# A change to a kernel

A Trainium2 kernel in raw Bass for eight cores. Each change is traced through the code before it is run; then its result is given, and at the end why.

## The inputs

From the reference program:

~~~python
D_MODEL = 4096
BATCH = 4
SEQ = 2048
DEPTH = 1
SGU_WIDTH = D_MODEL
SGU_GROUPS = 16
SGU_GROUP_DIM = SGU_WIDTH // SGU_GROUPS
CHUNK = 128
DIFF_HEADS = 16
DIFF_HEAD_DIM = D_MODEL // (2 * DIFF_HEADS)
DIFF_V_DIM = 2 * DIFF_HEAD_DIM
DIFF_QK_WIDTH = DIFF_HEADS * 2 * DIFF_HEAD_DIM
DIFF_WIDTH = DIFF_HEADS * DIFF_V_DIM
Q_BLOCK = 128
D_FF = 11008
CONV_WIDTH = 3
EPS = 1e-6
NEG_INF = -1e30
IN_SPLITS = (SGU_WIDTH, SGU_WIDTH, DIFF_QK_WIDTH, DIFF_QK_WIDTH, DIFF_WIDTH, SGU_WIDTH, DIFF_WIDTH)
IN_WIDTH = sum(IN_SPLITS)
kernel_name = "hybrid_sgu_diffattn_convffn_adaln"
def setup_inputs(seed: int = 0) -> dict:
    key = jax.random.key(seed)
    ks = jax.random.split(key, 24)
    L, D, F = DEPTH, D_MODEL, D_FF
    nrm = lambda k, shape, s: jax.random.normal(k, shape, jnp.float32) * s
    return {
        "x": nrm(ks[0], (BATCH, SEQ, D), 1.0),
        "c": nrm(ks[1], (BATCH, D), 1.0),
        "w_ada": nrm(ks[2], (L, D, 6 * D), 0.5 * D ** -0.5),
        "b_ada": nrm(ks[3], (L, 6 * D), 0.02),
        "norm1_g": 1.0 + nrm(ks[4], (L, D), 0.02),
        "norm2_g": 1.0 + nrm(ks[5], (L, D), 0.02),
        "w_in": nrm(ks[6], (L, D, IN_WIDTH), D ** -0.5),
        "sgu_norm_g": 1.0 + nrm(ks[7], (L, SGU_WIDTH), 0.02),
        "w_spatial": nrm(ks[8], (L, SGU_GROUPS, CHUNK, CHUNK), CHUNK ** -0.5),
        "b_spatial": 1.0 + nrm(ks[9], (L, SGU_GROUPS, CHUNK), 0.02),
        "q_norm_g": 1.0 + nrm(ks[10], (L, DIFF_HEAD_DIM), 0.02),
        "k_norm_g": 1.0 + nrm(ks[11], (L, DIFF_HEAD_DIM), 0.02),
        "lambda_q1": nrm(ks[12], (L, DIFF_HEAD_DIM), 0.1),
        "lambda_k1": nrm(ks[13], (L, DIFF_HEAD_DIM), 0.1),
        "lambda_q2": nrm(ks[14], (L, DIFF_HEAD_DIM), 0.1),
        "lambda_k2": nrm(ks[15], (L, DIFF_HEAD_DIM), 0.1),
        "subln_g": 1.0 + nrm(ks[16], (L, DIFF_V_DIM), 0.02),
        "w_out": nrm(ks[17], (L, D, D), D ** -0.5),
        "w_ff_up": nrm(ks[18], (L, D, 2 * F), D ** -0.5),
        "conv_w": nrm(ks[19], (L, CONV_WIDTH, 2 * F), CONV_WIDTH ** -0.5),
        "conv_b": nrm(ks[20], (L, 2 * F), 0.02),
        "w_ff_down": nrm(ks[21], (L, F, D), F ** -0.5),
    }
~~~

## The kernel

This version passes the check below. Parts that the changes do not touch are left out, as marked.

~~~python
# ... lines 1 to 4 stand in the diff
import concourse.mybir as mybir
from concourse.bass_utils import run_bass_kernel_spmd
F32 = mybir.dt.float32
BF16 = mybir.dt.bfloat16
I32 = mybir.dt.int32
AF = mybir.ActivationFunctionType
ALU = mybir.AluOpType
AX = mybir.AxisListType
EPS = 1e-6
# ... lines 14 to 18 left out
def even_tiles(n, mx):
    k = -(-n // mx)
    out, t = [], 0
    for i in range(k):
        w = n // k + (1 if i < n % k else 0)
        out.append((t, w))
        t += w
    return out
class Cfg:
    def __init__(self, D=4096, H=16, S=2048, F=11008, B=4, CUT=1128):
        self.D, self.H, self.S, self.F, self.B, self.CUT = D, H, S, F, B, CUT
        self.FC, self.FFC = D // 128, F // 128
        self.BASE = CUT // 128 * 128
        assert D == 256 * H and CUT % 2 == 0 and CUT > self.BASE
# ... lines 33 to 37 left out
        for name, w in [("ali", self.NALI), ("subg", 256), ("cT", self.FC), ("bada", 6 * self.FC), ("n1g", self.FC), ("n2g", self.FC),
                        ("sgug", self.FC), ("qg", 1), ("kg", 1), ("lam", 4), ("eps", 1),
                        ("convw", 3 * 2 * self.FFC), ("convb", 2 * self.FFC)]:
            o[name] = (n, w)
            n += w
        self.coff, self.NCST = o, n
class Role:
    def __init__(self, c, half):
# ... lines 46 to 58 left out
        for b in range(self.nlb):
            s, e = max(b * 128, self.qo), min(b * 128 + 128, self.lt)
            self.qblocks.append((self.lb0 + b, s - b * 128, e - s, s - self.qo))
# ... lines 62 to 70 left out
class SemPool:
    def __init__(self, nc, stack):
        self.nc, self.stack, self.h = nc, stack, []
    def get(self, i):
        while len(self.h) <= i:
            self.h.append(self.stack.enter_context(self.nc.semaphore(f"s{len(self.h)}")))
        return self.h[i]
class Buf:
    __slots__ = ("name", "last_w", "readers", "over")
    def __init__(self, name, over=()):
        self.name, self.last_w, self.readers, self.over = name, None, {}, list(over)
class Op:
    __slots__ = ("eng", "fns", "deps", "sem", "val", "needs_sig", "is_dma", "idx")
class Prog:
# ... lines 85 to 94 left out
    def op(self, eng, fns, reads=(), writes=(), dsem=None, deps=(), acc=False):
        if callable(fns):
            fns = [fns]
        o = Op()
        o.eng, o.fns, o.is_dma = eng, fns, dsem is not None
        o.sem = o.val = None
        o.needs_sig = False
        o.idx = self.nops
        self.nops += 1
        dd = {id(d): d for d in deps if d is not None}
        for b in reads:
            if b.last_w is not None:
                dd[id(b.last_w)] = b.last_w
        for b in writes:
            for ob in b.over:
                if ob.last_w is not None:
                    dd[id(ob.last_w)] = ob.last_w
                for r in ob.readers.values():
                    dd[id(r)] = r
            b.over = []
            if b.last_w is not None and not (acc and b.last_w.eng == eng and not b.last_w.is_dma):
                dd[id(b.last_w)] = b.last_w
            for r in b.readers.values():
                dd[id(r)] = r
        o.deps = list(dd.values())
        for d in o.deps:
            d.needs_sig = True
        key = ("dma", o.idx) if o.is_dma else eng
        for b in reads:
            b.readers[key] = o
        for b in writes:
            b.last_w = o
            b.readers = {}
        if o.is_dma:
            o.sem = dsem
            dsem.count += 16 * len(fns)
            o.val = dsem.count
            o.needs_sig = True
        self.q[eng].append(o)
        return o
# ... lines 135 to 169 left out
class Arena:
    def __init__(self, ap, lo, hi):
        self.ap, self.top, self.hi = ap, lo, hi
    def alloc(self, shape, dt):
        n = 1
        for s in shape[1:]:
            n *= s
        words = n if dt != BF16 else (n + 1) // 2
        off = self.top
        self.top += words
        assert self.top <= self.hi, f"arena overflow {self.top} > {self.hi}"
        v = self.ap[:, off:off + words]
        if dt != F32:
            v = v.bitcast(dt)[:, 0:n]
        if len(shape) == 3:
            v = v.rearrange("p (a b) -> p a b", a=shape[1])
        elif len(shape) == 4:
            v = v.rearrange("p (a b c) -> p a b c", a=shape[1], b=shape[2])
        return v
class Ring:
    def __init__(self, P, A, name, n, shape, dt, dma=False, over=(), views=None):
# ... lines 191 to 198 left out
class Front:
    def __init__(self, X, dst, Bd, src, tiles, A, nx):
        c, P = X.c, X.P
        self.X, self.dst, self.Bd, self.src, self.tiles, self.FC = X, dst, Bd, src, tiles, c.FC
# ... lines 203 to 206 left out
        self.acc = A.alloc([128, n], F32)
# ... lines 208 to 223 left out
    def raw(self, ti, fc):
        X, P = self.X, self.X.P
# ... lines 226 to 230 left out
        av = self.acc[:, a:a + w]
        if fc == 0:
            P.op("act", lambda e: e.activation(out=av, in_=xv, func=AF.Square), reads=[xb], writes=[self.Bacc[ti]])
        else:
# ... lines 235 to 237 left out
            P.op("dve", lambda e: e.tensor_tensor(out=av, in0=av, in1=qv, op=ALU.add), reads=[self.sq.b[q]], writes=[self.Bacc[ti]])
        if fc == self.FC - 1:
            X.later(3000, lambda: self.roots(ti), [("rs", ti)])
    def roots(self, ti):
        X, P = self.X, self.X.P
        assert X.cur == LNEXP
        a, w = self.tiles[ti]
        D = X.c.D
        bk = X.bank()
        blocks = [(b, min(128, a + w - b)) for b in range(a, a + w, 128)]
        for i, (b, m) in enumerate(blocks):
            self.token_sum(ti, b, m, self.X.ps[0:m, bk * 512 + 2 * i:bk * 512 + 2 * i + 2], bk)
        full = [x for x in blocks if x[1] == 128]
        for bs in ([full] if full else []) + [[x] for x in blocks if x[1] < 128]:
            i, m = blocks.index(bs[0]), bs[0][1]
            src = X.ps[0:m, bk * 512 + 2 * i:bk * 512 + 2 * (i + len(bs))].rearrange("p (a b) -> p a b", b=2)[:, :, 0:1]
            self.invert(src, self.rsT[0:m, bs[0][0] // 128:bs[0][0] // 128 + len(bs)].rearrange("p (a b) -> p a b", b=1), m, bk, self.BrsT[ti])
        bk2 = X.bank()
        o = X.ps[:, bk2 * 512:bk2 * 512 + w]
        P.op("pe", lambda e: e.matmul(o, lhsT=X.ones_f, rhs=self.acc[:, a:a + w], start=True, stop=True), reads=[self.Bacc[ti], X.Bones], writes=[X.Bps[bk2]])
        self.invert(o, self.rsb[:, a:a + w], 128, bk2, self.Brsb[ti])
    def token_sum(self, ti, b, m, o, bk):
        X = self.X
        X.P.op("pe", lambda e: e.matmul(o, lhsT=self.acc[:, b:b + m], rhs=X.ones_f[:, 0:2], start=True, stop=True), reads=[self.Bacc[ti], X.Bones], writes=[X.Bps[bk]], acc=True)
    def invert(self, src, dst, m, bk, B):
        X, P = self.X, self.X.P
        P.op("act", lambda e: e.activation(out=dst, in_=src, func=AF.Ln, bias=X.cc("eps")[0:m, :], scale=1.0 / X.c.D), reads=[X.Bps[bk], X.Bcst], writes=[B])
# ... lines 265 to 269 left out
    def final(self, ti, fc):
        X, P = self.X, self.X.P
# ... lines 272 to 275 left out
        P.op("dve", lambda e: e.scalar_tensor_tensor(out=xv, in0=xv, scalar=X.s1c[:, fc:fc + 1], in1=self.rsb[:, a:a + w], op0=ALU.mult, op1=ALU.mult),
             reads=[self.Brsb[ti], X.Bs1], writes=[xb])
        P.op("act", lambda e: e.activation(out=self.dst[:, fc, a:a + w], in_=xv, func=AF.Identity, bias=X.modT[:, fc:fc + 1], scale=1.0),
             reads=[xb, X.Bmod[0]], writes=[self.Bd[ti]], acc=True)
# ... lines 280 to 283 left out
class Ctx:
    def __init__(self, c, r, P, T, arena, AW, ps):
        self.c, self.r, self.P, self.T, self.arena, self.AW, self.ps = c, r, P, T, arena, AW, ps
        self.Bps = [Buf(f"ps{i}") for i in range(8)]
        self.clk = 0.0
        self.delayed = []
        self.pend = set()
        self.bg = None
        self.bg_every = 1e9
        self.bg_last = 0.0
# ... lines 294 to 299 stand in the diff
        while True:
            due = [d for d in self.delayed if d[0] <= self.clk]
            if not due:
                break
            d = min(due, key=lambda x: (x[0], x[1]))
            self.delayed.remove(d)
            self.done(d)
# ... lines 307 to 312 stand in the diff
        except StopIteration:
            self.bg = None
    def bg_set(self, gen, every):
        self.bg_drain()
        self.bg, self.bg_every, self.bg_last = gen, every, self.clk
    def bg_drain(self):
        while self.bg is not None:
            self.bg_step()
            self.clk_idle(300)
# ... lines 322 to 325 left out
    def later(self, ns, fn, keys):
        self.pend |= set(keys)
        self.delayed.append((self.clk + ns, len(self.delayed) + self.P.nops * 1000, fn, frozenset(keys)))
    def done(self, d):
        d[2]()
        for k in d[3]:
            if k[0] == "ps":
# ... lines 333 to 339 left out
    def force(self, key):
        while key in self.pend:
            d = min(self.delayed, key=lambda x: (x[0], x[1]))
            self.delayed.remove(d)
            self.done(d)
    def take(self, ring):
        k = ring.next()
        self.force((id(ring), k))
        return k
    def flush(self):
        self.bg_drain()
        while self.delayed:
            self.clk = max(self.clk, min(d[0] for d in self.delayed))
            self.tick(0)
    def bank(self):
        free = [k for k in range(self.nbank) if k not in self.busy]
        ks = [k for k in free if ("ps", k) not in self.pend]
        if not ks:
            self.force(("ps", min(free, key=lambda x: self.bank_use[x])))
            return self.bank()
        k = min(ks, key=lambda x: self.bank_use[x])
        self.bank_use[k] = self.bank_i
        self.bank_i += 1
        return k
    def mm(self, bk, out, pairs, reads, ncols, sub=4):
        n = len(pairs)
        self.busy.add(bk)
        for s in range(0, n, sub):
            fns = [(lambda e, l=l, rr=rr, i=i: e.matmul(out, lhsT=l, rhs=rr, start=(i == 0), stop=(i == n - 1)))
                   for i, (l, rr) in list(enumerate(pairs))[s:s + sub]]
            self.P.op("pe", fns, reads=reads, writes=[self.Bps[bk]], acc=True)
# ... lines 371 to 373 left out
    def cc(self, name, i=0, w=1):
        o, _ = self.c.coff[name]
        return self.cst[:, o + i:o + i + w]
    def setup(self):
        c, r, P, T = self.c, self.r, self.P, self.T
        FC = c.FC
        AW = self.AW
        small = Arena(self.arena, 0, AW)
        self.modT = small.alloc([128, 6 * FC], F32); self.Bmod = [Buf(f"mod{i}") for i in range(6)]
        self.s1c = small.alloc([128, FC], F32); self.s2c = small.alloc([128, FC], F32)
        self.Bs1, self.Bs2 = Buf("s1"), Buf("s2")
# ... lines 385 to 391 stand in the diff
        self.WR0 = self.MID - WRW
        self.R2 = self.SMALL
        self.R1 = self.R2 + max(FC * r.lt // 2, 12288)
        mid = Arena(self.arena, self.MID, AW)
        self.cst = mid.alloc([128, c.NCST], F32); self.Bcst = Buf("cst")
        self.ones_f = mid.alloc([128, 128], F32); self.ones_b = mid.alloc([128, 128], BF16); self.Bones = Buf("ones")
        self.ident = mid.alloc([128, 128], BF16); self.tri = mid.alloc([128, 128], BF16); self.Bid = Buf("id")
        self.scb = mid.alloc([128, FC], BF16); self.Bsc = Buf("scb")
# ... lines 400 to 405 stand in the diff
                    lambda e: e.dma_start(out=self.tri, in_=T["msk"][:, 1, :])], writes=[self.Bid], dsem=idt)
        P.op("dve", lambda e: e.memset(self.ones_f, 1.0), writes=[self.Bones])
        P.op("dve", lambda e: e.memset(self.ones_b, 1.0), writes=[self.Bones])
# ... lines 409 to 414 stand in the diff
        P.op("pe", lambda e: e.matmul(self.ps[:, 0:2], lhsT=self.ones_f, rhs=self.lp, start=True, stop=True),
             reads=[self.Blam, self.Bones], writes=[self.Bps[0]])
        P.op("act", lambda e: e.activation(out=self.le, in_=self.ps[:, 0:2], func=AF.Exp), reads=[self.Bps[0]], writes=[self.Blam])
        P.op("dve", lambda e: e.tensor_tensor(out=self.lt_, in0=self.le[:, 1:2], in1=self.le[:, 0:1], op=ALU.subtract),
             reads=[self.Blam], writes=[self.Blam])
        P.op("dve", lambda e: e.tensor_scalar_add(out=self.neglam, in0=self.lt_, scalar1=-LAMBDA_INIT), reads=[self.Blam], writes=[self.Blam])
        P.op("dve", lambda e: e.tensor_scalar_add(out=self.omlam, in0=self.neglam, scalar1=1.0), reads=[self.Blam], writes=[self.Blam])
        P.op("dve", lambda e: e.tensor_scalar_mul(out=self.cc("subg", 0, 256), in0=self.cc("subg", 0, 256), scalar1=1.0 - LAMBDA_INIT),
             reads=[self.Bcst], writes=[self.Bcst])
        self.wr = Ring(P, None, "w", 3, None, BF16, dma=True,
                       views=[Arena(self.arena, self.WR0 + k * self.SW, self.MID).alloc([128, FC, 256], BF16) for k in range(3)])
# ... lines 426 to 429 left out
    def tab(self, name):
        if self.cur != name:
            self.force("norm")
            self.cur = name
            self.P.op("act", lambda e: e.preload_act_table_set(name))
    def w_issue(self, now):
        P = self.P
        while self.issued < len(self.stream):
            i = self.issued
# ... lines 439 to 444 stand in the diff
            self.issued += 1
    def w_run(self, units):
        self.stream = units
        self.slot_of, self.before = [], []
        used = [-1] * len(self.wr.v)
        for i, u in enumerate(units):
            k = min(range(u[2]) if isinstance(u[2], int) else u[2], key=lambda x: used[x])
            self.slot_of.append(k)
            self.before.append(used[k])
            used[k] = i + (u[5] if len(u) > 5 else 0)
        for i, u in enumerate(units):
            self.w_issue(i)
            if u[3] is not None:
                u[3]()
            u[1](self.wr.v[self.slot_of[i]], self.wr.b[self.slot_of[i]])
    def together(self, units, run):
        held = []
        def member(i, u):
            def consume(wv, wb):
                held.append((wv, wb))
                if i == len(units) - 1:
                    run(held)
            return (u[0], consume, u[2], u[3], u[4], len(units) - 1 - i)
        return [member(i, u) for i, u in enumerate(units)]
    def ada_unit(self, part, p):
        c, P = self.c, self.P
        FC = c.FC
        gi = part * (c.D // 256) + p
        def consume(wv, wb):
            bk = self.bank()
            o = self.ps[:, bk * 512:bk * 512 + 2]
            for l in range(2):
                self.mm(bk, o[:, l:l + 1], [(wv[:, kc, l * 128:(l + 1) * 128], self.scb[:, kc:kc + 1]) for kc in range(FC)],
                        [wb, self.Bsc], 1, sub=FC)
            j = part * FC + 2 * p
            P.op("dve", lambda e: e.tensor_tensor(out=self.modT[:, j:j + 2], in0=o, in1=self.cc("bada", j, 2), op=ALU.add),
                 reads=[self.Bps[bk], self.Bcst], writes=[self.Bmod[part]], acc=True)
            if part in (1, 4):
                dst, g, Bd = (self.s1c, "n1g", self.Bs1) if part == 1 else (self.s2c, "n2g", self.Bs2)
                P.op("dve", lambda e: e.scalar_tensor_tensor(out=dst[:, 2 * p:2 * p + 2], in0=self.modT[:, j:j + 2], scalar=1.0,
# ... lines 485 to 490 stand in the diff
        tw_max = max(w for _, w in tiles)
        rings = [Ring(P, Ax, f"xin{i}", min(24, (Ax.hi - Ax.top) // tw_max), [128, tw_max], F32, dma=True, over=ov)
                 for i, (Ax, ov) in enumerate([(AX1, over1), (AX2, over2)])]
        sq = Ring(P, A, "sq", 2, [128, tw_max], F32, over=over)
        acc = A.alloc([128, tw_max], F32); Bacc = Buf("acc", over)
        rs = [A.alloc([128, w], F32) for _, w in tiles]
        Brs = [Buf(f"rs{i}", over) for i in range(len(tiles))]
        def load(xin, ti, fc):
# ... lines 499 to 503 left out
        def one(ti, fc, xv, xb):
            w = tiles[ti][1]
            q = sq.next()
            tgt, Bt = (acc[:, 0:w], Bacc) if fc == 0 else (sq.v[q][:, 0:w], sq.b[q])
            P.op("act", lambda e: e.activation(out=tgt, in_=xv, func=AF.Square), reads=[xb], writes=[Bt])
            if fc:
                P.op("dve", lambda e: e.tensor_tensor(out=acc[:, 0:w], in0=acc[:, 0:w], in1=tgt, op=ALU.add), reads=[Bt], writes=[Bacc])
            if fc == FC - 1:
                bk = self.bank()
                o = self.ps[:, bk * 512:bk * 512 + w]
                P.op("pe", lambda e: e.matmul(o, lhsT=self.ones_f, rhs=acc[:, 0:w], start=True, stop=True),
                     reads=[Bacc, self.Bones], writes=[self.Bps[bk]])
                P.op("act", lambda e: e.activation(out=rs[ti], in_=o, func=AF.Ln, bias=self.cc("eps"), scale=1.0 / D),
                     reads=[self.Bps[bk], self.Bcst], writes=[Brs[ti]])
                P.op("act", lambda e: e.activation(out=rs[ti], in_=rs[ti], func=AF.Exp, scale=-0.5), writes=[Brs[ti]])
        def two(ti, fc, xv, xb):
            a, w = tiles[ti]
            P.op("dve", lambda e: e.scalar_tensor_tensor(out=xv, in0=xv, scalar=self.s1c[:, fc:fc + 1], in1=rs[ti],
                                                         op0=ALU.mult, op1=ALU.mult), reads=[Brs[ti], self.Bs1], writes=[xb])
            P.op("act", lambda e: e.activation(out=dst[:, fc, a:a + w], in_=xv, func=AF.Identity, bias=self.modT[:, fc:fc + 1], scale=1.0),
                 reads=[xb, self.Bmod[0]], writes=[Bd[ti]], acc=True)
        def steps(fn, xin):
            todo = [(ti, fc) for ti in range(len(tiles)) for fc in range(FC)]
            got = {}
            def step(i):
                for j in range(len(got), min(i + xin.n, len(todo))):
                    got[j] = load(xin, *todo[j])
                fn(todo[i][0], todo[i][1], *got[i])
            return [lambda i=i: step(i) for i in range(len(todo))]
# ... lines 533 to 538 left out
    def norm_epi(self, bk, o, w, gname, dst, Bdst, after=None, key=None):
        P = self.P
        sqb = self.sqb
        a = self.take(sqb)
        P.op("act", lambda e: e.activation(out=sqb.v[a][:, 0:w], in_=o, func=AF.Square), reads=[self.Bps[bk]], writes=[sqb.b[a]])
        def rest():
            assert self.cur == LNEXP
            xb = self.bank()
            xo = self.ps[:, xb * 512:xb * 512 + w]
            P.op("pe", lambda e: e.matmul(xo, lhsT=self.ones_b, rhs=sqb.v[a][:, 0:w], start=True, stop=True),
                 reads=[sqb.b[a], self.Bones], writes=[self.Bps[xb]])
            q = self.rq.next()
            rv = self.rq.v[q][:, 0:w]
            P.op("act", lambda e: e.activation(out=rv, in_=xo, func=AF.Ln, bias=self.cc("eps"), scale=1.0 / 128), reads=[self.Bps[xb], self.Bcst], writes=[self.rq.b[q]])
            P.op("act", lambda e: e.activation(out=rv, in_=rv, func=AF.Exp, scale=-0.5), writes=[self.rq.b[q]])
            P.op("dve", lambda e: e.scalar_tensor_tensor(out=dst, in0=o, scalar=self.cc(gname), in1=rv, op0=ALU.mult, op1=ALU.mult),
                 reads=[self.Bps[bk], self.rq.b[q], self.Bcst], writes=[Bdst], acc=True)
            if after:
                after()
        self.later(min(2500, 0.45 * self.c.FC * w / 2.4), rest, [("ps", bk), (id(sqb), a), "norm"] + ([key] if key else []))
    def gemm_f(self, wv, wb, hb, Bh, htiles, off, tiles, epi):
        for l in range(2):
            for (t0, w) in tiles:
                bk = self.bank()
                o = self.ps[:, bk * 512:bk * 512 + w]
                self.mm(bk, o, [(wv[:, kc, l * 128:(l + 1) * 128], hb[:, kc, off + t0:off + t0 + w]) for kc in range(self.c.FC)],
                        [wb] + self.tile_bufs(Bh, htiles, off + t0, w), w)
                epi(l, t0, w, bk, o)
    def gemm_t(self, wv, wb, hb, Bh, htiles, lt, epi, span=None):
        lo, hi = span or (0, lt)
        for b in range(lo // 128, -(-hi // 128)):
            m = min(128, lt - b * 128)
            bk = self.bank()
            o = self.ps[0:m, bk * 512:bk * 512 + 256]
            self.mm(bk, o, [(hb[:, kc, b * 128:b * 128 + m], wv[:, kc, :]) for kc in range(self.c.FC)],
                    [wb] + self.tile_bufs(Bh, htiles, b * 128, m), 256, sub=8)
            epi(b, m, bk, o)
    def mixer(self):
        c, r, P, T = self.c, self.r, self.P, self.T
        D, H, FC = c.D, c.H, c.FC
        W = lambda kind, h: T["w_in"][kind * (D // 256) + h]
        OU, OVA, OQ, OK, OVB, OGA, OGB = range(7)
# ... lines 581 to 590 stand in the diff
        Bvs = [[Buf(f"vcs{h}_{b}") for b in range(-(-r.lk // 128))] for h in range(H)]
        if r.half == 0:
            n0, hx, src = LT, hloc, T["x_loc"]
            AF1 = A1
        else:
            n0, src = r.ctx, T["x_ctx"]
            hx = A1.alloc([128, FC, n0], BF16)
            AF1 = Arena(self.arena, self.R2, self.R1)
        tiles0 = tiles_of(n0, 384)
        NT = len(tiles0)
        B0 = [Buf(f"h{i}") for i in range(NT)]
        fr = Front(self, hx, B0, src, tiles0, AF1, 12)
        st = Ring(P, A1, "st", 4 if r.half else 12, [128, 512 if r.half else 256], BF16, dma=True)
        for k in range(3, 5):
            self.wr.v.append(AF1.alloc([128, FC, 256], BF16))
            self.wr.b.append(Buf(f"w{k}"))
            self.wr.s.append(P.dsem(f"w{k}"))
        over1 = fr.bufs + st.b + self.wr.b[3:]
        blk = 256 / 2.4 + 2.5
        def scale_unit(p, u):
            def consume(wv, wb):
                u[1](wv, wb)
                for fc in range(2 * p, 2 * p + 2):
                    fr.raw(0, fc)
            return (u[0], consume, 5, None, 4)
        units = [scale_unit(p, u) for p, u in enumerate(scale)]
        def v_raw(h, wv, wb, span):
            def epi(b, m, bk, o):
                ti = b * 128 // 384
                self.force(("rs", ti))
                k = self.take(st)
                dv = st.v[k][0:m, 0:256]
                P.op("dve", lambda e: e.tensor_scalar_mul(out=dv, in0=o, scalar1=fr.rsT[0:m, b:b + 1]), reads=[self.Bps[bk], fr.BrsT[ti]], writes=[st.b[k]])
                P.op("sp", lambda e: e.dma_start(out=T["vc_s"][h][0:m, b, :], in_=dv), reads=[st.b[k]], writes=[Bvs[h][b]], dsem=st.s[k])
            self.gemm_t(wv, wb, hx, B0, tiles0, n0, epi, span)
        def v_first(held):
            for ti, (a, w) in enumerate(tiles0):
# ... lines 628 to 630 left out
                for h, (wv, wb) in enumerate(held):
                    v_raw(h, wv, wb, (a, a + w))
        def v_last(held):
            P.op("dve", lambda e: e.tensor_copy(out=self.shb, in_=self.modT[:, 0:FC]), reads=[self.Bmod[0]], writes=[self.Bshb])
            fr.again()
            for ti, (a, w) in enumerate(tiles0):
                for i, (wv, wb) in enumerate(held):
# ... lines 638 to 641 left out
        units += self.together([(W(OVB, h), None, 5, None, 4) for h in range(ng)], v_first)
        mid = [v_unit(h) for h in range(ng, H - ng)]
        left = [(u[0], u[1], 5, None, 4) for u in shift]
        for i, u in enumerate(mid):
            n = -(-len(left) // (len(mid) - i + 1))
            units += left[:n] + [u]
# ... lines 648 to 653 left out
        else:
# ... lines 655 to 672 left out
            def k_ctx(h, wv, wb, tiles):
                def epi(l, t0, w, bk, o):
                    k = self.take(st)
                    dv = st.v[k][:, 0:w]
                    def after():
                        P.op("sp", lambda e: e.dma_start(out=T["kc_s"][h][:, l, t0:t0 + w], in_=dv), reads=[st.b[k]], writes=[Bks[h].setdefault((l, t0), Buf(f"kcs{h}_{l}_{t0}"))], dsem=st.s[k])
# ... lines 679 to 693 left out
        def va_bufs():
            self.force("norm")
            A = A1 if r.half == 0 else Arena(self.arena, self.R1, self.WR0)
# ... lines 697 to 745 left out
        def head_bufs():
            va = self.vst.b + [self.Bjunk, self.Bssq, self.Brv]
            A = Arena(self.arena, self.R1, self.WR0)
# ... lines 749 to 947 left out
        self.By = [Buf(f"ys{h}") for h in range(H)]
# ... lines 949 to 953 left out
        for h in range(H):
            k = h % 2
            def ck(wv, wb, h=h, k=k):
                if h == 0:
                    self.nbank = 4
                    for b in range(4, 8):
                        self.force(("ps", b))
# ... lines 961 to 972 left out
            def cv(wv, wb, h=h, k=k):
                v_bias(h, wv, wb)
                def epi(b, m, bk, o):
                    self.force("bias")
                    P.op("dve", lambda e: e.tensor_tensor(out=hd["V"].v[k][0:m, r.lb0 + b, 0:256], in0=o, in1=self.vb.v[0][0:m, :], op=ALU.subtract),
                         reads=[self.Bps[bk], self.vb.b[0]], writes=[hd["V"].b[k]], acc=True)
# ... lines 979 to 981 left out
                self.force("head")
            def gate(name, func):
                def f(wv, wb, h=h):
                    self.tab("gelu_and_others" if func == AF.Gelu else "sigmoid_and_others")
                    def epi(l, t0, w, bk, o):
                        P.op("act", lambda e: e.activation(out=hd[name].v[0][:, l, t0:t0 + w], in_=o, func=func), reads=[self.Bps[bk]], writes=[hd[name].b[0]], acc=True)
# ... lines 988 to 992 left out
                    (W(OGA, h), gate("gA", AF.Sigmoid), True), (W(OU, h), gate("u", AF.Gelu), True)]
        places = [i for i, x in enumerate(seq) if x[2]]
        at = {places[n * len(places) // len(ada_late)]: u for n, u in enumerate(ada_late)} if ada_late else {}
        assert len(at) == len(ada_late) or len(places) < len(ada_late)
        for i, x in enumerate(seq):
            units.append((x[0], x[1], 3, None, 2))
            if i in at:
                ada_late.remove(at[i])
# ... lines 1001 to 1006 stand in the diff
            def f():
                for _ in range(n):
                    try:
                        next(self.last)
                    except StopIteration:
                        return
                    self.tick(700)
            return f
        nn = -(-(nitems + 2) // max(1, len(ada_hold)))
        for i, u in enumerate(ada_hold):
# ... lines 1017 to 1022 left out
            units.append((u[0], u[1], 3, pre, 2))
# ... lines 1024 to 1031 left out
        return units
    def load_y(self, h0, h1):
        c, r, P = self.c, self.r, self.P
        if h0 == 0:
            self.hy = Arena(self.arena, self.R2, self.R1).alloc([128, c.FC, r.nq], BF16)
            self.Bhy = [Buf(f"hy{h}", self.hloc_buf if h == 0 else []) for h in range(c.H)]
        for h in range(h0, h1):
            assert self.By[h].last_w is not None
# ... lines 1040 to 1046 left out
    def out_proj(self):
        c, r, P, T = self.c, self.r, self.P, self.T
        FC, D, NQ = c.FC, c.D, r.nq
        xx = {}
        Bx1 = [[Buf(f"x1_{fc}_{i}") for i in range(len(r.qtiles))] for fc in range(FC)]
        self.Bx1 = Bx1
        def bufs():
            A = Arena(self.arena, self.R1 + FC * NQ // 2, self.WR0)
            tw = max(w for _, w in r.qtiles)
            xx["acc"] = A.alloc([128, NQ], F32)
            xx["Bacc"] = [Buf(f"acc{i}", self.head_all) for i in range(len(r.qtiles))]
            xx["x"] = Ring(P, A, "xo", min(6, (self.WR0 - A.top) // tw), [128, tw], F32, dma=True, over=self.head_all)
            xx["sq"] = self.cst[:, 0:tw]
            xx["Bsq"] = Buf("sqo", [self.Bcst])
            self.x_bufs = xx["x"].b + xx["Bacc"]
            self.norm2_bufs(xx)
        np_ = D // 256
# ... lines 1064 to 1066 left out
        def load_x(cc, ti):
# ... lines 1068 to 1070 left out
            P.op("sp", lambda e: e.dma_start(out=xv, in_=T["x_loc"][cc * 128:(cc + 1) * 128, r.qo + t0:r.qo + t0 + w]), writes=[xx["x"].b[xi]], dsem=xx["x"].s[xi])
            return xi, xv, xx["x"].b[xi]
        def block(wv, wb, l, cc, ti, t0, w):
# ... lines 1074 to 1088 left out
            P.op("sp", lambda e: e.dma_start(out=T["x1_s"][cc * 128:(cc + 1) * 128, t0:t0 + w], in_=xv), reads=[xb], writes=[Bx1[cc][ti]], dsem=xx["x"].s[xi])
            av, ab = xx["acc"][:, t0:t0 + w], xx["Bacc"][ti]
# ... lines 1091 to 1096 left out
        def unit(p):
            def consume(wv, wb):
                if p == 0:
                    bufs()
                for l in range(2):
                    for ti, (t0, w) in enumerate(r.qtiles):
                        block(wv, wb, l, 2 * p + l, ti, t0, w)
            return (T["w_out"][p], consume, (1 - p % 2,), self.last_flush if p == 0 else None, 2)
        units = [unit(p) for p in range(np_)]
# ... lines 1106 to 1116 left out
    def norm2_bufs(self, xx):
        c, r, P, T = self.c, self.r, self.P, self.T
        FC, D, NQ = c.FC, c.D, r.nq
# ... lines 1120 to 1122 left out
        A = Arena(self.arena, self.WR0 + 2 * self.SW, self.MID)
# ... lines 1124 to 1160 left out
    def up_proj(self):
        c, r, P, T = self.c, self.r, self.P, self.T
        FC, FFC, NQ, NO = c.FC, c.FFC, r.nq, r.no
# ... lines 1164 to 1174 left out
        def bufs():
            A = Arena(self.arena, hi - tail_words, hi)
# ... lines 1177 to 1190 left out
        def conv(src, Bs, dst, Bd, ch):
            cw = lambda jj: self.cc("convw", jj * 2 * FFC + ch)
            P.op("dve", lambda e: e.tensor_scalar(out=dst, in0=src[:, 0:NO], scalar1=cw(0), scalar2=self.cc("convb", ch), op0=ALU.mult, op1=ALU.add),
                 reads=[Bs, self.Bcst], writes=[Bd])
            for jj in (1, 2):
                P.op("dve", lambda e, jj=jj: e.scalar_tensor_tensor(out=dst, in0=src[:, jj:NO + jj], scalar=cw(jj), in1=dst, op0=ALU.mult, op1=ALU.add),
                     reads=[Bs, self.Bcst], writes=[Bd])
        def block(wv, wb, l, dst, Bd, ti, t0, w):
            bk = self.bank()
            o = self.ps[:, bk * 512:bk * 512 + w]
            self.mm(bk, o, [(wv[:, kc, l * 128:(l + 1) * 128], self.h2[:, kc, t0:t0 + w]) for kc in range(FC)], [wb, self.Bh2[ti]], w, sub=FC)
            P.op("act", lambda e: e.activation(out=dst[:, z + t0:z + t0 + w], in_=o, func=AF.Copy), reads=[self.Bps[bk]], writes=[Bd], acc=True)
        def unit(ch):
            def consume(wv, wb):
                dsts = take()
                for ti in range(len(r.qtiles)):
                    tile(wv, wb, dsts, ti)
                rest(ch, dsts)
            return (T["w_up"][ch], consume, slots_of(ch), None, 0 if ch == 2 else 2)
        def slots_of(ch):
            return (1,) if ch == 0 else (0,) if ch == 1 else 3
        def take():
            out = []
            for n in ("g", "v"):
                k = bb[n].next()
                out.append((bb[n].v[k], bb[n].b[k]))
# ... lines 1217 to 1220 left out
        def rest(ch, dsts):
            (gv, Bg), (vv, Bv) = dsts
            cg, cv, sg = bb["cg"], bb["cv"], bb["sg"]
            conv(gv, Bg, cg.v[0], cg.b[0], ch)
            P.op("act", lambda e: e.activation(out=sg.v[0], in_=cg.v[0], func=AF.Silu), reads=[cg.b[0]], writes=[sg.b[0]])
            conv(vv, Bv, cv.v[0], cv.b[0], FFC + ch)
            if ch in self.pre:
                P.op("dve", lambda e: e.tensor_tensor(out=self.hb6[:, ch, :], in0=sg.v[0], in1=cv.v[0], op=ALU.mult), reads=[sg.b[0], cv.b[0]], writes=[self.Bpre[ch]])
            else:
                ks = bb["st"].next()
                P.op("dve", lambda e: e.tensor_tensor(out=bb["st"].v[ks], in0=sg.v[0], in1=cv.v[0], op=ALU.mult), reads=[sg.b[0], cv.b[0]], writes=[bb["st"].b[ks]])
                P.op("sp", lambda e: e.dma_start(out=T["act_s"][ch][:, 0:NO], in_=bb["st"].v[ks]), reads=[bb["st"].b[ks]], writes=[self.Bas[ch]], dsem=bb["st"].s[ks])
        def first_two(held):
            for ti in range(len(r.qtiles)):
                while ti not in self.normed:
                    if self.bg is None:
                        self.force("root")
                    else:
                        self.bg_step()
                if ti == len(r.qtiles) - 1:
                    self.bg_drain()
                    self.wr.b[2].over = list(self.xr_bufs)
                    self.tab("silu_and_others")
                if ti == 0:
                    bufs()
                    ds = [take() for _ in held]
                for (wv, wb), d in zip(held, ds):
                    tile(wv, wb, d, ti)
# ... lines 1249 to 1255 stand in the diff
        self.nbank = 8
        tw = max(w for _, w in r.otiles)
        KG = 11
        lo = self.SMALL
# ... lines 1260 to 1266 stand in the diff
        nx = min(5, (self.AW - top - 4 * KG * 64) // tw)
        A = Arena(self.arena, max(top, self.AW - (4 * KG * 64 + nx * tw)), self.AW)
        w6 = Ring(P, A, "w6", 4, [128, KG, 128], BF16, dma=True)
        for k in range(4):
            w6.b[k].over = dead(A.top - (4 - k) * KG * 64, A.top - (3 - k) * KG * 64)
        x0 = A.top
        xin = Ring(P, A, "x6", nx, [128, tw], F32, dma=True, over=dead(x0, self.AW))
        def chunk_bufs(a, b):
            return dead(lo + a * NO // 2, lo + b * NO // 2)
        runs = []
        for ch in range(FFC):
            kind = (ch in self.pre, tuple(id(b) for b in chunk_bufs(ch, ch + 1)))
            if runs and runs[-1][2] == kind and ch - runs[-1][0] < KG:
                runs[-1][1] = ch + 1
            else:
                runs.append([ch, ch + 1, kind])
        first = [self.wr.b[self.slot_of[-3]], self.wr.b[self.slot_of[-2]]]
        def rank(run):
# ... lines 1285 to 1289 left out
            return 3 if any(b in self.Bh2 or b in self.wr.b for b in bs) else 2
        runs.sort(key=lambda x: (rank(x), x[0]))
# ... lines 1292 to 1301 left out
        plan += [([cc], [(a, min(FFC, a + KG)) for a in range(0, FFC, KG)]) for cc in range(per, FC)]
        pieces = [(cc, a, b) for ccs, segs in plan for a, b in segs for cc in ccs]
        issued = [0]
        def issue(upto):
            while issued[0] <= min(upto, len(pieces) - 1):
                load_w(issued[0] % 4, *pieces[issued[0]])
                issued[0] += 1
        def load_w(k, cc, a, b):
            P.op("pool", lambda e: e.dma_start(out=w6.v[k][:, 0:b - a, :], in_=T["w_down"][cc][:, a:b, :]), writes=[w6.b[k]], dsem=w6.s[k])
        outs = []
        def load_x(cc, t0, w):
            xi = xin.next()
            P.op("sp", lambda e: e.dma_start(out=xin.v[xi][:, 0:w], in_=T["x1_s"][cc * 128:(cc + 1) * 128, r.halo + t0:r.halo + t0 + w]),
                 reads=self.Bx1[cc], writes=[xin.b[xi]], dsem=xin.s[xi])
            return xi
        def piece(k, a, b, t0, w, bk, begin, end):
            o = self.ps[:, bk * 512:bk * 512 + w]
            for s in range(a, b, 4):
                ks = list(range(s, min(b, s + 4)))
                P.op("pe", [(lambda e, kc=kc: e.matmul(o, lhsT=w6.v[k][:, kc - a, :], rhs=self.hb6[:, kc, t0:t0 + w], start=(begin and kc == a), stop=(end and kc == b - 1))) for kc in ks],
                     reads=[w6.b[k]] + [self.Bpre[x] for x in ks], writes=[self.Bps[bk]], acc=True)
        def store(cc, t0, w, bk, xi):
            xv = xin.v[xi][:, 0:w]
            P.op("dve", lambda e: e.scalar_tensor_tensor(out=xv, in0=self.ps[:, bk * 512:bk * 512 + w], scalar=self.modT[:, 5 * FC + cc:5 * FC + cc + 1],
                                                         in1=xv, op0=ALU.mult, op1=ALU.add), reads=[self.Bps[bk], self.Bmod[5]], writes=[xin.b[xi]])
            outs.append(P.op("sp", lambda e: e.dma_start(out=T["outT"][cc * 128:(cc + 1) * 128, t0:t0 + w], in_=xv), reads=[xin.b[xi]], dsem=xin.s[xi]))
        pi = 0
        for ccs, segs in plan:
            bks = {(cc, t): self.bank() for cc in ccs for t in range(len(r.otiles))}
            xs = {}
            for n, (a, b) in enumerate(segs):
                for cc in ccs:
                    issue(pi + 3)
                    if n == len(segs) - 1:
                        xs[cc] = [load_x(cc, t0, w) for t0, w in r.otiles]
                    for t, (t0, w) in enumerate(r.otiles):
                        piece(pi % 4, a, b, t0, w, bks[cc, t], n == 0, n == len(segs) - 1)
                    pi += 1
                    if n == len(segs) - 1:
                        for t, (t0, w) in enumerate(r.otiles):
                            store(cc, t0, w, bks[cc, t], xs[cc][t])
        return outs
    def emit(self):
# ... lines 1345 to 1350 stand in the diff
    c = cfg
    D, H, S, F, FC, FFC = c.D, c.H, c.S, c.F, c.FC, c.FFC
    nc = bass.Bass("TRN2", target_bir_lowering=False)
    dt_in = lambda n, s, d=F32: nc.dram_tensor(n, s, d, kind="ExternalInput").ap()
    scr = lambda n, s, d=BF16: nc.dram_tensor(n, s, d, kind="Internal").ap()
    NLB = max(r.nlb for r in c.roles)
    NQM = max(r.nq for r in c.roles)
    T = {
        "half": dt_in("half", [1, 1], I32),
        "x_loc": dt_in("x_loc", [D, c.LMAX]), "x_ctx": dt_in("x_ctx", [D, c.BASE]),
        "cst": dt_in("cst", [128, c.NCST]), "msk": dt_in("msk", [128, 2, 128], BF16),
        "wsT": dt_in("wsT", [H, 128, 128]), "bsp": dt_in("bsp", [H, 128]),
        "w_ada": dt_in("w_ada", [6 * D // 256, 128, FC * 256]), "w_in": dt_in("w_in", [7 * D // 256, 128, FC * 256]),
        "w_out": dt_in("w_out", [D // 256, 128, FC * 256]), "w_up": dt_in("w_up", [FFC, 128, FC * 256]),
        "w_down": dt_in("w_down", [FC, 128, FFC, 128]),
        "outT": nc.dram_tensor("outT", [D, c.NOMAX], F32, kind="ExternalOutput").ap(),
        "kc_s": scr("kc_s", [H, 128, 2, c.BASE]), "vc_s": scr("vc_s", [H, 128, max(c.BASE // 128, NLB), 256]),
        "vA_s": scr("vA_s", [H, 128, NLB, 256]), "y_s": scr("y_s", [H, 128, 2, NQM]),
        "x1_s": scr("x1_s", [D, NQM], F32), "act_s": scr("act_s", [FFC, 128, c.NOMAX]),
    }
    with ExitStack() as st:
        AW = 53184
        arena_t = st.enter_context(nc.sbuf_tensor("arena", [128, AW], F32))
        ps_t = st.enter_context(nc.psum_tensor("ps", [128, 4096], F32))
        pool = SemPool(nc, st)
        progs = []
        for r in c.roles:
            P = Prog(pool)
            Ctx(c, r, P, T, arena_t[:, :], AW, ps_t[:, :]).emit()
            progs.append(P)
        assert len(pool.h) < 250, len(pool.h)
# ... lines 1382 to 1404 left out
def shared_inputs(cfg, inp):
    c = cfg
    D, H, F, FC, FFC = c.D, c.H, c.F, c.FC, c.FFC
# ... lines 1408 to 1422 left out
def host_inputs(cfg, inp, core):
# ... lines 1424 to 1426 left out
    FC, FFC = c.FC, c.FFC
# ... lines 1428 to 1458 left out
    for core, res in enumerate(results):
# ... lines 1460 to 1474 left out
~~~

## The check

Each version is built for the chip and then run in the instruction-level simulator with its race detector on. The run must end, and the outputs must be finite and agree with the reference within bounds. A version can fail by a data race, a semaphore race, a deadlock, NaN or inf, wrong values, a read of memory that it has not written, or a refusal by the build. The simulator fills memory that was never written with NaN and refuses most reads of bytes that still belong to an earlier tile. The race detector takes semaphore waits and drains, with what follows from them, as order. Queue order serves between TensorE's matmuls and transposes, except in the row-tile case below; on another engine it does not order a compute instruction's write after an earlier compute instruction's read, whatever the distance. It also counts as data races, when nothing orders them, two engines on one PSUM bank and 32-partition quadrant, reads included; two matmuls from different row tiles of one tiling mode into one bank and quadrant; and two Pool instructions in which different Q7 cores both read or both write the same 16 partitions, the cores being counted from each operand's start partition. A wait on an engine's compute instruction covers its earlier compute instructions. Most reads of SBUF or PSUM bytes last written under another tensor's name are refused, padding included.

## Change 1, to the kernel above

~~~diff
--- before.py
+++ after.py
@@ -1,4 +1,5 @@
 import math
+import collections
 from contextlib import ExitStack
 import numpy as np
 import concourse.bass as bass
@@ -294,6 +295,7 @@
         self.bank_i = 0
         self.bank_use = [-1] * 8
         self.busy = set()
+        self.side, self.side_every, self.side_last = collections.deque(), 720.0, 0.0
         self.nbank = 8
     def tick(self, ns):
         self.clk += ns
@@ -307,6 +309,12 @@
         while self.bg is not None and self.clk - self.bg_last >= self.bg_every:
             self.bg_last += self.bg_every
             self.bg_step()
+        while self.side and self.clk - self.side_last >= self.side_every:
+            self.side_last += self.side_every
+            self.side.popleft()[1]()
+    def side_finish(self, key=None):
+        while any(key is None or x[0] == key for x in self.side):
+            self.side.popleft()[1]()
     def bg_step(self):
         try:
             next(self.bg)
@@ -385,7 +393,7 @@
         self.neglam = small.alloc([128, 1], F32); self.Blam = Buf("lam")
         self.lp = small.alloc([128, 2], F32); self.le = small.alloc([128, 2], F32); self.lt_ = small.alloc([128, 1], F32)
         self.SMALL = small.top
-        midw = c.NCST + 128 + 64 + 64 + 64 + 64 + FC // 2 + 64
+        midw = c.NCST + 512 + FC + 128 + 64 + 64 + 64 + 64 + FC // 2 + 64
         self.SW = max(FC * 128, 6 * max(w for _, w in r.qtiles) + r.nq)
         WRW = 3 * self.SW
         self.MID = AW - midw
@@ -400,6 +408,8 @@
         self.rvA = mid.alloc([128, r.nlb], F32); self.Brv = Buf("rvA")
         self.shb = mid.alloc([128, FC], BF16); self.Bshb = Buf("shb")
         self.omlam = mid.alloc([128, 1], F32)
+        self.scf = mid.alloc([128, FC], F32); self.Bscf = Buf("scf")
+        self.adacc = mid.alloc([128, 2, 256], F32); self.Badacc = [Buf("adacc0"), Buf("adacc1")]
         P.op("sp", lambda e: e.dma_start(out=self.cst, in_=T["cst"]), writes=[self.Bcst], dsem=P.dsem("cst"))
         idt = P.dsem("id")
         P.op("sp", [lambda e: e.dma_start(out=self.ident, in_=T["msk"][:, 0, :]),
@@ -409,6 +419,7 @@
         self.cur = None
         self.tab("silu_and_others")
         P.op("act", lambda e: e.activation(out=self.scb, in_=self.cc("cT", 0, FC), func=AF.Silu), reads=[self.Bcst], writes=[self.Bsc])
+        P.op("act", lambda e: e.activation(out=self.scf, in_=self.cc("cT", 0, FC), func=AF.Silu), reads=[self.Bcst], writes=[self.Bscf])
         self.tab(LNEXP)
         P.op("dve", lambda e: e.tensor_tensor(out=self.lp, in0=self.cc("lam", 0, 2), in1=self.cc("lam", 2, 2), op=ALU.mult),
              reads=[self.Bcst], writes=[self.Blam])
@@ -439,6 +450,7 @@
             if self.before[i] >= now or now < i - self.stream[i][4]:
                 break
             k = self.slot_of[i]
+            self.side_finish(id(self.wr.b[k]))
             src, dst = self.stream[i][0], self.wr.v[k]
             P.op("pool", lambda e, dst=dst, src=src: e.dma_start(out=dst.rearrange("p a b -> p (a b)"), in_=src),
                  writes=[self.wr.b[k]], dsem=self.wr.s[k])
@@ -485,6 +497,41 @@
                                                              in1=self.cc(g, 2 * p, 2), op0=ALU.add, op1=ALU.mult),
                      reads=[self.Bmod[part], self.Bcst], writes=[Bd], acc=True)
         return (self.T["w_ada"][gi], consume, 3, None, 2)
+    def ada_side(self, part, p):
+        c, P = self.c, self.P
+        FC = c.FC
+        gi = part * (c.D // 256) + p
+        def consume(wv, wb):
+            self.side_finish()
+            self.force("ada")
+            acc, Ba = self.adacc, self.Badacc
+            self.side_last = self.clk
+            def step(kc):
+                av, Bv = acc[:, kc % 2, :], Ba[kc % 2]
+                if kc < 2:
+                    P.op("dve", lambda e: e.tensor_scalar_mul(out=av, in0=wv[:, kc, :], scalar1=self.scf[:, kc:kc + 1]), reads=[wb, self.Bscf], writes=[Bv])
+                else:
+                    P.op("dve", lambda e: e.scalar_tensor_tensor(out=av, in0=wv[:, kc, :], scalar=self.scf[:, kc:kc + 1], in1=av, op0=ALU.mult, op1=ALU.add),
+                         reads=[wb, self.Bscf], writes=[Bv])
+                if kc == FC - 1:
+                    self.later(1500, end, ["ada"])
+            def end():
+                bk = self.bank()
+                o = self.ps[:, bk * 512:bk * 512 + 4]
+                P.op("pe", [(lambda e, l=l, x=x: e.matmul(o[:, 2 * l:2 * l + 2], lhsT=acc[:, x, l * 128:(l + 1) * 128], rhs=self.ones_f[:, 0:2], start=(x == 0), stop=(x == 1)))
+                            for l in range(2) for x in range(2)],
+                     reads=Ba + [self.Bones], writes=[self.Bps[bk]])
+                j = part * FC + 2 * p
+                P.op("dve", lambda e: e.tensor_tensor(out=self.modT[:, j:j + 2].rearrange("p (a b) -> p a b", b=1), in0=o.rearrange("p (a b) -> p a b", a=2)[:, :, 0:1],
+                                                      in1=self.cc("bada", j, 2).rearrange("p (a b) -> p a b", b=1), op=ALU.add),
+                     reads=[self.Bps[bk], self.Bcst], writes=[self.Bmod[part]], acc=True)
+                if part == 4:
+                    P.op("dve", lambda e: e.scalar_tensor_tensor(out=self.s2c[:, 2 * p:2 * p + 2], in0=self.modT[:, j:j + 2], scalar=1.0,
+                                                                 in1=self.cc("n2g", 2 * p, 2), op0=ALU.add, op1=ALU.mult),
+                         reads=[self.Bmod[part], self.Bcst], writes=[self.Bs2], acc=True)
+            for kc in range(FC):
+                self.side.append((id(wb), lambda kc=kc: step(kc)))
+        return (self.T["w_ada"][gi], consume, 3, None, 2, 1)
     def fill(self, dst, Bd, src, t0, tiles, A, over, AX1, over1, AX2, over2):
         c, P = self.c, self.P
         FC, D = c.FC, c.D
@@ -581,10 +628,10 @@
         LT, NQ = r.lt, r.nq
         hloc = Arena(self.arena, self.R2, self.R1).alloc([128, FC, LT], BF16)
         A1 = Arena(self.arena, self.R1, self.WR0)
-        ada_late = [self.ada_unit(part, p) for part in (2, 3, 4, 5) for p in range(D // 256)]
-        hold = min(6, len(ada_late))
-        ada_hold = ada_late[len(ada_late) - hold:]
-        ada_late = ada_late[:len(ada_late) - hold]
+        hold = min(6, D // 256)
+        ada_late = [self.ada_side(part, p) for part in (2, 3, 4) for p in range(D // 256)]
+        ada_hold = [self.ada_unit(5, p) for p in range(hold)]
+        self.ada_up = [self.ada_side(5, p) for p in range(hold, D // 256)]
         NP = D // 256
         scale, shift = [self.ada_unit(1, p) for p in range(NP)], [self.ada_unit(0, p) for p in range(NP)]
         ng = 3 if H >= 8 else 1
@@ -1001,6 +1048,8 @@
                 units.append(at[i])
         units += ada_late
         def last_begin():
+            self.side_finish()
+            self.force("ada")
             self.tab(LNEXP)
             self.last = bg_items(H - 1)
         def last_steps(n):
@@ -1249,7 +1298,14 @@
             for ch, d in enumerate(ds):
                 rest(ch, d)
         units = [unit(ch) for ch in range(FFC)]
-        return self.together(units[:2], first_two) + units[2:]
+        out = self.together(units[:2], first_two)
+        at_ch = {4 + n * (FFC - 12) // max(1, len(self.ada_up)): u for n, u in enumerate(self.ada_up)}
+        assert len(at_ch) == len(self.ada_up) or not self.ada_up
+        for ch in range(2, FFC):
+            out.append(units[ch])
+            if ch in at_ch:
+                out.append(at_ch[ch])
+        return out
     def down(self):
         c, r, P, T = self.c, self.r, self.P, self.T
         FC, FFC, NO = c.FC, c.FFC, r.no
@@ -1260,7 +1316,7 @@
         top = lo + FFC * NO // 2
         regs = [(self.R1 - self.tail_words, self.R1, self.up_bufs + self.up_over), (self.R1, self.R1 + FC * r.nq // 2, self.Bh2),
                 (self.R1 + FC * r.nq // 2, self.WR0, self.head_all + self.x_bufs),
-                (self.MID, self.AW, [self.Bcst, self.Bones, self.Bid, self.Bsc, self.Brv])]
+                (self.MID, self.AW, [self.Bcst, self.Bones, self.Bid, self.Bsc, self.Brv, self.Bscf] + self.Badacc)]
         regs += [(self.WR0 + k * self.SW, self.WR0 + (k + 1) * self.SW, [self.wr.b[k]]) for k in range(3)]
         def dead(x, y):
             return [b for (p, q, bs) in regs if p < y and x < q for b in bs]
@@ -1345,6 +1401,7 @@
         self.setup()
         units = self.mixer() + self.out_proj() + self.up_proj()
         self.w_run(units)
+        self.side_finish()
         self.flush()
         self.P.assign(self.down())
 def build(cfg):
~~~

### Trace

1. The diff, in order.
 - `collections` is imported. `Ctx` gains a deque `side`, a period of 720 and `side_last`; `tick` pops due steps; `side_finish` pops them until none carries a key.
 - `midw` grows by 512 + FC = 544 words. `scf` [128,32] F32 and `adacc` [128,2,256] F32 are allocated in `mid`, with `Bscf` and `Badacc`.
 - A second Silu activation writes `scf`.
 - `w_issue` calls `side_finish(id(self.wr.b[k]))` before reusing a slot.
 - `ada_side` does the weight product on DVE and sums over partitions with four matmuls.
 - The mixer's ada units: parts 2, 3 and 4 as 48 side units, part 5 p 0..5 as `ada_unit`, part 5 p 6..15 in `ada_up`.
 - `last_begin` finishes the side work; `up_proj` inserts `ada_up`; `down` lists the new buffers; `emit` finishes side work before `flush`.

2. Space inside `mid`. NCST = NALI+256+32+192+96+7+516+172 = NALI+1271. Allocations after `cst`: ones 128, ones_b 64, ident and tri 128, scb 16, rvA (nlb, about 9), shb 16, omlam 1, then scf 32 and adacc 512. The old allowance was 464 against about 362 used; both sides grow by 544. `mid` fits.

3. Space elsewhere. SMALL = 192+64+1+2+2+1 = 262. midw = NALI+2279, MID = 50905−NALI, WR0 = MID−12288 = 38617−NALI. If the first half has lt = nq = 1128, R1 = 18310. In `out_proj`, the arena starts at 18310+18048 = 36358 and holds 2259−NALI words. `acc` takes 1128, leaving 1131−NALI for ring `xo` at 376 words a slot: two slots for NALI from 4 to 379, where four or three stood before. Can a shorter ring break something? `Ring` reuse is tracked by `Buf` at emission, so two slots only slow it. The prefetch lines and NALI are left out, so a margin stays open there. The mixer arenas that end at `WR0` shrink by 544 words; their totals cannot be formed.

4. Is `scf` written before a read? Its activation reads `cst` under `Bcst` and writes `Bscf`; each step lists `Bscf` in reads. `cT` is the same source as `scb`. It runs with the silu table chosen just above. Closed by `reads=[wb, self.Bscf]`.

5. The arithmetic, by hand. kc=0: `adacc[:,0] = w[:,0,:]*scf[:,0]`; kc=1 fills half 1; kc=2 adds into half 0; kc=31 adds into half 1 and schedules `end`. Both halves are overwritten first at kc<2, so nothing remains from a previous unit. `end` uses lhsT = acc[:, x, l*128:...], rhs = ones[:,0:2]: output partition m gets the sum over partitions of column l*128+m, x=0 and x=1 added. This is the product `ada_unit` formed. Columns 0:2 carry l=0, 2:4 carry l=1; the add takes columns 0 and 2 as [128,2,1] against `modT[:, j:j+2]`. Shapes agree.

6. Does the second `start` destroy l=0? The Trainium skill's PSUM page says `first_mm` clears the bank's bits, not its data. The order is l=0 x=0, x=1, then l=1: group 0 is complete before its bits go. The values survive.

7. Hardware legality. DVE reads a bf16 tensor, an fp32 [P,1] scalar and an fp32 tensor, all in SBUF at partition 0. The VectorE page asks that two SBUF inputs start in one quadrant, and they do. The PSUM add has one PSUM input. The fp32 matmul with two ones columns has the form of `token_sum`.

8. Are `adacc` accesses ordered? A step lists `Bv` in writes without `acc`, so the previous writer of that half and the PE reader are dependencies, same-engine ones included, which matters because the DVE drain does not secure a read after write. The matmuls read both `Badacc`. A next unit's kc=0 gets the PE op through `b.readers`. Can `end` be emitted after the next unit's steps? `consume` runs `side_finish()` then `force("ada")` before appending. Closed.

9. Does the weight slot survive? `used[k] = i + 1`, so a new user has `before = i+1` and issues at now ≥ i+2. `w_issue` first pops the remaining steps of that buffer, so the DMA depends on the last DVE reader. Could a unit be consumed unissued? That needs `before >= now` at its own index, hence, where a side unit held the slot, a unit directly after it in the same slot. Free choice among three takes the least used: after consecutive side units i, i+1, i+2 the slots hold i+1, i+2, i+3, and unit i+3 takes `before = i+1`. The fixed-slot units of `out_proj` follow six `ada_hold` units, which do not extend; `up_proj` insertions begin after ch 4.

10. Insertion indices. 10 units: 4 + n*74//10 gives 4, 11, 18, ..., 70: distinct, below 86. The last three stream entries stay channel units, so `slot_of[-3]` and `[-2]` keep meaning. In the mixer, 48 units with at least 48 places give 48 keys; fewer places meet the second arm of the assert.

11. Banks. `end` may run inside a `tick` within `mm`. `mm` adds its bank to `busy`, and `bank()` excludes it and forces pending ones; in the head phase only `range(4)` is open. `end` consumes its bank in the same call. In `down`, banks are taken without `busy`, but no tick runs there, and `side_finish` plus `flush` precede it.

12. Consumers. Part 2 is needed in `out_proj`, 3 and 4 in norm2. `last_begin` finishes side and `end`, so emission order, and with it `Bmod` and `Bs2`, covers all of them. Forcing could run a `rest` early; `tab` forces "norm" before changing the table, so its assert holds. Part 5 feeds `store` through `Bmod[5]`, complete at emit's finish.

13. Late reads of `bada`. `out_proj` uses `cst[:, 0:tw]` as scratch. Side units of part 5 read from column NALI+288+160+12 = NALI+460. With tiles of 376, or 461 for 922 columns, columns 0..460 are overwritten, so NALI ≥ 1 keeps the read clear. A 512-wide tile would need NALI ≥ 52; the tiling line and NALI are left out. Even tiles make this clear, narrowly.

14. `down` reuses MID for `w6` and `x6`; `Bscf` and both `Badacc` are in the list, so their last readers are waited for. hb6 ends at 262+48504 = 48766, below MID for any NALI under 2139, so late `ones_f` and `bada` reads are safe.

15. Forecast: a pass. The riskiest new access is the spread-out DVE read of a weight slot while DMAs refill slots; `self.side_finish(id(self.wr.b[k]))` before the DMA closes it. What remains is unseen widths: the `xo` ring and the scratch over `cst`.

Verdict before the run: it passes the check (chance of passing: 77 in 100).

### Result

The version passed the check. It also gave the right result on a Trainium2 chip.

## Why change 1 passed

A near version failed with a data race:

~~~text
RaceCondition: Single-core race (core 0)
READ(arena) without proper synchronization with prior op WRITE(arena) which is DVE instruction #487, but this READ is only synchronized with DVE instructions through #486.
Prior Instruction I-150281 : DVE TensorScalarPtr out=[dt.float32@arena_set+52826:[[53184, 128], [1, 256]]] in=[dt.bfloat16@arena_set+85426:[[106368, 128], [1, 256]], dt.float32@arena_set+52794:[[53184, 128], [1, 1]]] op0=AluOpType.mult reverse0=False op1=AluOpType.bypass reverse1=False apply_transpose=False is_tensor_scalar_addr=False is_scalar_tensor_tensor=False is_tensor_tensor_scan=False negate_second_output=False 
[cut]
~~~

From that version to this one (the hunks that bear on the fault; 4 others are left out):

~~~diff
--- before.py
+++ after.py
@@ -508,9 +508,10 @@
             self.side_last = self.clk
             def step(kc):
-                if kc == 0:
-                    P.op("dve", lambda e: e.tensor_scalar_mul(out=acc, in0=wv[:, 0, :], scalar1=self.scf[:, 0:1]), reads=[wb, self.Bscf], writes=[Ba])
+                av, Bv = acc[:, kc % 2, :], Ba[kc % 2]
+                if kc < 2:
+                    P.op("dve", lambda e: e.tensor_scalar_mul(out=av, in0=wv[:, kc, :], scalar1=self.scf[:, kc:kc + 1]), reads=[wb, self.Bscf], writes=[Bv])
                 else:
-                    P.op("dve", lambda e: e.scalar_tensor_tensor(out=acc, in0=wv[:, kc, :], scalar=self.scf[:, kc:kc + 1], in1=acc, op0=ALU.mult, op1=ALU.add),
-                         reads=[wb, self.Bscf], writes=[Ba], acc=True)
+                    P.op("dve", lambda e: e.scalar_tensor_tensor(out=av, in0=wv[:, kc, :], scalar=self.scf[:, kc:kc + 1], in1=av, op0=ALU.mult, op1=ALU.add),
+                         reads=[wb, self.Bscf], writes=[Bv])
                 if kc == FC - 1:
                     self.later(1500, end, ["ada"])
~~~

The accumulation could most easily have broken at a DVE read straight after a DVE write of the same bytes. In `scalar_tensor_tensor`, `in1=av` is also `out=av`, yet in that call only `Bv` in `writes` records that read. `Prog.op` skips the dependency on the last writer when `acc` is true and both ops are on one engine.

The near version gave those steps `writes=[Ba], acc=True`. Its message names as unsynchronised the `TensorScalarPtr` with `op0=AluOpType.mult`, writing 256 words at 52826 from a bf16 slice and a scalar at 52794. That fits the `kc == 0` multiply. The reader is cut off; likely it is the `kc == 1` step, since it is synchronised only through #486 and the write is #487.

This version writes `reads=[wb, self.Bscf], writes=[Bv])` without `acc`. Every step from kc=2 therefore depends on the write two steps earlier in its half, `acc[:, kc % 2, :]`. The half alone would order nothing; the kept dependency does.

The deciding rule is in the code (`Prog.op`) and in the message. The Trainium skill's VectorE page agrees that the drain does not make a same-engine read after write safe. The near version on a chip: not run.

The trace in hindsight. The forecast was right. Step 8 decided it: "A step lists `Bv` in writes without `acc`". Step 15 ranked the weight-slot refill as riskiest, while the near version broke at the accumulator step 8 had closed.

Steps 3 and 13 left NALI open and rested on left-out tiling. The message helps: 52826 − 52794 = 32 words of `scf`, and 85426 / 2 = 42713 likely is slot 1. If the near version's `midw` grew by 256 + FC, for its accumulator of 256 words, that gives NALI 256, and the offset 52794 gives nlb 9. Then `xo` has 1131 − 256 = 875 words, two slots of 376, and the `bada` reads start at 716, clear even of a 512-wide tile. The pass settles that these widths built and ran; the order of part 2 to 4 readers in step 12 also rested partly on left-out lines.

To carry over. When a change makes a DVE op accumulate in place over successive instructions, check that the builder still records a dependency on the previous write: here `acc=True` drops it, and DVE queue order does not replace it.
